# A change to a kernel

A Trainium2 kernel in raw Bass for eight cores. Each change is traced through the code before it is run; then its result is given, and at the end why.

## The reference

~~~python
import jax, jax.numpy as jnp
from jax import lax
import numpy as np
D_MODEL = 1024
BATCH = 4
SEQ = 8192
DEPTH = 2
CHUNK = 64
N_EVEN = (DEPTH + 1) // 2
N_ODD = DEPTH // 2
A_WIDTH = D_MODEL // 2
A_HEADS = 4
A_HEAD_DIM = A_WIDTH // A_HEADS
A_BLOCK = 128
B_WIDTH = D_MODEL // 2
POOL_WINDOWS = (2, 4, 8, 16)
B_GROUPS = len(POOL_WINDOWS)
B_GROUP_DIM = B_WIDTH // B_GROUPS
EVEN_IN = 2 * A_WIDTH + B_WIDTH
EVEN_MIX = A_WIDTH + B_WIDTH
C_WIDTH = D_MODEL // 2
C_KERNEL = 31
D_WIDTH = D_MODEL // 2
D_KERNEL = 3
ODD_IN = 2 * C_WIDTH + 3 * D_WIDTH
ODD_MIX = C_WIDTH + D_WIDTH
D_FF = -(-8 * D_MODEL // (3 * 256)) * 256
EPS = 1e-6
kernel_name = "hybrid_gmlp_pool_conformer_shortconv_trunk"
def rmsnorm(x, g):
    xf = x.astype(jnp.float32)
    y = xf * lax.rsqrt(jnp.mean(xf * xf, axis=-1, keepdims=True) + EPS)
    return (y * g.astype(jnp.float32)).astype(x.dtype)
def layernorm(x, g, b):
    xf = x.astype(jnp.float32)
    mu = jnp.mean(xf, axis=-1, keepdims=True)
    var = jnp.mean(jnp.square(xf - mu), axis=-1, keepdims=True)
    y = (xf - mu) * lax.rsqrt(var + EPS)
    return (y * g.astype(jnp.float32) + b.astype(jnp.float32)).astype(x.dtype)
def causal_depthwise_conv(x, w):
    k, c = w.shape
    return lax.conv_general_dilated(
        x, w[:, None, :].astype(x.dtype), window_strides=(1,), padding=[(k - 1, 0)],
        dimension_numbers=("NWC", "WIO", "NWC"), feature_group_count=c)
def mixer_a(u, v, w_s, b_s, ln_g, ln_b):
    bsz, s, _ = u.shape
    v = layernorm(v, ln_g, ln_b).reshape(bsz, s // A_BLOCK, A_BLOCK, A_HEADS, A_HEAD_DIM)
    pos = jnp.arange(A_BLOCK)
    mask = (pos[:, None] // CHUNK) >= (pos[None, :] // CHUNK)
    w = jnp.where(mask[None], w_s, jnp.zeros_like(w_s))
    sv = jnp.einsum("hij,bnjhd->bnihd", w, v) + b_s.T[None, None, :, :, None]
    return u * sv.reshape(bsz, s, A_WIDTH)
def mixer_b(x, w_pool, scale):
    bsz, s, _ = x.shape
    xf = x.astype(jnp.float32)
    csum = jnp.cumsum(xf, axis=1)
    t = jnp.arange(s)
    outs = []
    for gi, win in enumerate(POOL_WINDOWS):
        sl = slice(gi * B_GROUP_DIM, (gi + 1) * B_GROUP_DIM)
        cg = csum[..., sl]
        shifted = jnp.pad(cg, ((0, 0), (win, 0), (0, 0)))[:, :s]
        cnt = jnp.minimum(t + 1, win).astype(jnp.float32)[None, :, None]
        outs.append((cg - shifted) / cnt - xf[..., sl])
    pooled = jnp.stack(outs, axis=2).astype(x.dtype)
    y = jnp.einsum("bsgc,gcd->bsgd", pooled, w_pool).reshape(bsz, s, B_WIDTH)
    return y * scale
def mixer_c(a, g, w_dw, b_dw, ln_g, ln_b):
    h = a * jax.nn.sigmoid(g)
    h = causal_depthwise_conv(h, w_dw) + b_dw
    h = layernorm(h, ln_g, ln_b)
    return jax.nn.silu(h)
def mixer_d(bg, cg, xin, w_dw):
    return bg * causal_depthwise_conv(cg * xin, w_dw)
def swiglu(h, wg, wu, wd):
    return (jax.nn.silu(h @ wg) * (h @ wu)) @ wd
def setup_inputs(seed: int = 0) -> dict:
    key = jax.random.key(seed)
    ks = jax.random.split(key, 24)
    f = jnp.float32
    def nrm(k, shape, fan_in):
        return jax.random.normal(k, shape, f) * (fan_in ** -0.5)
    def gain(k, shape):
        return jnp.ones(shape, f) + 0.02 * jax.random.normal(k, shape, f)
    def small(k, shape):
        return 0.02 * jax.random.normal(k, shape, f)
    return {
        "x": jax.random.normal(ks[0], (BATCH, SEQ, D_MODEL), f),
        "even_w_in": nrm(ks[1], (N_EVEN, D_MODEL, EVEN_IN), D_MODEL),
        "even_w_out": nrm(ks[2], (N_EVEN, EVEN_MIX, D_MODEL), EVEN_MIX),
        "a_w_s": nrm(ks[3], (N_EVEN, A_HEADS, A_BLOCK, A_BLOCK), A_BLOCK),
        "a_b_s": gain(ks[4], (N_EVEN, A_HEADS, A_BLOCK)),
        "a_ln_g": gain(ks[5], (N_EVEN, A_WIDTH)),
        "a_ln_b": small(ks[6], (N_EVEN, A_WIDTH)),
        "b_w_pool": nrm(ks[7], (N_EVEN, B_GROUPS, B_GROUP_DIM, B_GROUP_DIM), B_GROUP_DIM),
        "b_scale": gain(ks[8], (N_EVEN, B_WIDTH)),
        "odd_w_in": nrm(ks[9], (N_ODD, D_MODEL, ODD_IN), D_MODEL),
        "odd_w_out": nrm(ks[10], (N_ODD, ODD_MIX, D_MODEL), ODD_MIX),
        "c_w_dw": nrm(ks[11], (N_ODD, C_KERNEL, C_WIDTH), C_KERNEL),
        "c_b_dw": small(ks[12], (N_ODD, C_WIDTH)),
        "c_ln_g": gain(ks[13], (N_ODD, C_WIDTH)),
        "c_ln_b": small(ks[14], (N_ODD, C_WIDTH)),
        "d_w_dw": nrm(ks[15], (N_ODD, D_KERNEL, D_WIDTH), D_KERNEL),
        "norm_mix_g": gain(ks[16], (DEPTH, D_MODEL)),
        "norm_ffn_g": gain(ks[17], (DEPTH, D_MODEL)),
        "ffn_w_gate": nrm(ks[18], (DEPTH, D_MODEL, D_FF), D_MODEL),
        "ffn_w_up": nrm(ks[19], (DEPTH, D_MODEL, D_FF), D_MODEL),
        "ffn_w_down": nrm(ks[20], (DEPTH, D_FF, D_MODEL), D_FF),
        "final_norm_g": gain(ks[21], (D_MODEL,)),
    }
def reference(x, even_w_in, even_w_out, a_w_s, a_b_s, a_ln_g, a_ln_b, b_w_pool, b_scale,
              odd_w_in, odd_w_out, c_w_dw, c_b_dw, c_ln_g, c_ln_b, d_w_dw,
              norm_mix_g, norm_ffn_g, ffn_w_gate, ffn_w_up, ffn_w_down, final_norm_g):
    h = x
    for layer in range(DEPTH):
        hn = rmsnorm(h, norm_mix_g[layer])
        if layer % 2 == 0:
            e = layer // 2
            z = hn @ even_w_in[e]
            za = jax.nn.gelu(z[..., :2 * A_WIDTH])
            u, v = za[..., :A_WIDTH], za[..., A_WIDTH:]
            zb = z[..., 2 * A_WIDTH:]
            ya = mixer_a(u, v, a_w_s[e], a_b_s[e], a_ln_g[e], a_ln_b[e])
            yb = mixer_b(zb, b_w_pool[e], b_scale[e])
            h = h + jnp.concatenate([ya, yb], axis=-1) @ even_w_out[e]
        else:
            o = layer // 2
            z = hn @ odd_w_in[o]
            ca = z[..., :C_WIDTH]
            cgt = z[..., C_WIDTH:2 * C_WIDTH]
            off = 2 * C_WIDTH
            dbg = z[..., off:off + D_WIDTH]
            dcg = z[..., off + D_WIDTH:off + 2 * D_WIDTH]
            dxin = z[..., off + 2 * D_WIDTH:]
            yc = mixer_c(ca, cgt, c_w_dw[o], c_b_dw[o], c_ln_g[o], c_ln_b[o])
            yd = mixer_d(dbg, dcg, dxin, d_w_dw[o])
            h = h + jnp.concatenate([yc, yd], axis=-1) @ odd_w_out[o]
        h = h + swiglu(rmsnorm(h, norm_ffn_g[layer]), ffn_w_gate[layer], ffn_w_up[layer],
                       ffn_w_down[layer])
    return rmsnorm(h, final_norm_g)
~~~

## The kernel

This version passes the check below. Parts that the changes do not touch are left out, as marked.

~~~python
import numpy as np
from contextlib import ExitStack
import concourse.bass as bass
import concourse.mybir as mybir
from concourse.bass_utils import run_bass_kernel_spmd
F32 = mybir.dt.float32
BF16 = mybir.dt.bfloat16
AF = mybir.ActivationFunctionType
ALU = mybir.AluOpType
NCORES = 8
BATCH = 4
SEQ = 8192
D = 1024
DFF = 2816
KC = D // 128
FC = DFF // 128
T = 512
EPS = 1e-6
POOL_WINDOWS = (2, 4, 8, 16)
CK = 31
DK = 3
SLOT = 4096
# ... lines 23 to 28 stand in the diff
    ENG = ("pe", "act", "dve", "pool", "sp")
    def __init__(self):
        self.ops = []
        self.last_w = {}
# ... lines 33 to 35 left out
    def _add(self, eng, fn, reads, writes, is_dma=False, dsem=None):
# ... lines 37 to 72 left out
    def pe(self, fn, reads=(), writes=()):
        return self._add("pe", fn, reads, writes)
    def act(self, fn, reads=(), writes=()):
        return self._add("act", fn, reads, writes)
    def dve(self, fn, reads=(), writes=()):
        return self._add("dve", fn, reads, writes)
    def pool(self, fn, reads=(), writes=()):
        return self._add("pool", fn, reads, writes)
    def dma(self, eng, fn, dsem, reads=(), writes=()):
        return self._add(eng, fn, reads, writes, is_dma=True, dsem=dsem)
    def raw_wait(self, eng, dsem, value):
        op = self._add(eng, None, (), ())
        op.rawwait = (dsem, value)
        return op
# ... lines 87 to 112 left out
    def emit(self, eng_name, eng, esem, dsems, final_waits=()):
        waited = {}
        for op, lst in zip(self.ops, self.need):
# ... lines 116 to 118 left out
            for d in lst:
                if d.is_dma:
                    key = ("d", d.dsem)
# ... lines 122 to 127 left out
            for key, val in req.items():
                if waited.get(key, 0) >= val:
                    continue
                waited[key] = val
                sem = dsems[key[1]] if key[0] == "d" else esem[key[1]]
                eng.wait_ge(sem, val)
            if op.rawwait is not None:
# ... lines 135 to 141 left out
        for key, val in final_waits:
            sem = dsems[key[1]] if key[0] == "d" else esem[key[1]]
            eng.wait_ge(sem, val)
def build_nc(tpc):
    order = {"u": [], "g": []}
# ... lines 147 to 157 stand in the diff
    NBLK = T // 128
    nrows = 128 + tpc
    nc = bass.Bass("TRN2", target_bir_lowering=False)
# ... lines 161 to 173 stand in the diff
    avec_d = din("avec", [128, 12])
    bsbc_d = din("bsbc", [128, 512])
    wpool_d = din("wpool", [128, 512])
    pgen_d = din("pgen", [128, 512])
    pfirst_d = din("pfirst", [128, 512])
    pprev_d = din("pprev", [128, 64])
    cw_d = din("cw", [128, 4 * CK])
    dw_d = din("dw", [128, 4 * DK])
    cvec_d = din("cvec", [128, 12])
    ident_d = din("ident", [128, 128])
    out_d = nc.dram_tensor("out", [tpc, D], F32, kind="ExternalOutput")
    P = Prog()
    es = ExitStack()
    def sb(name, shape, dt):
        return es.enter_context(nc.sbuf_tensor("sb_" + name, list(shape), dt))
    ident = sb("ident", [128, 128], BF16)
# ... lines 190 to 192 left out
    avec = sb("avec", [128, 12], F32)
    Bc = sb("Bc", [128, 4, 128], F32)
    wpool = sb("wpoolb", [128, 4, 128], BF16)
    pgen = sb("pgenb", [128, 4, 128], BF16)
    pfirst = sb("pfirstb", [128, 4, 128], BF16)
    pprev = sb("pprevb", [128, 4, 16], BF16)
    cw = sb("cw", [128, 4 * CK], F32)
    dw = sb("dw", [128, 4 * DK], F32)
# ... lines 201 to 207 stand in the diff
    mixE = sb("mixE", [128, KC, W], BF16)
# ... lines 209 to 214 stand in the diff
    NF = 10
    Fall = sb("Fall", [128, NF, W], F32)
    Fp = [Fall[:, i, :] for i in range(NF)]
    acc = sb("acc", [128, 4, T], F32)
    gbuf = [sb(f"g{i}", [128, D], F32) for i in range(2)]
    stats = sb("stats", [128, 6 * 8], F32)
    mv = sb("mv", [128, 2 * 8], F32)
    rsd = sb("rsd", [128, 24], F32)
    wring = [sb(f"wr{i}", [128, SLOT], BF16) for i in range(NSLOT)]
# ... lines 224 to 226 left out
    def next_bank():
        while bank_ctr[0] % 8 in held:
            bank_ctr[0] += 1
        b = bank_ctr[0] % 8
        bank_ctr[0] += 1
# ... lines 232 to 238 stand in the diff
        return ("F", i)
    def cload(dst_ap, src_ap, key):
        P.dma("sp", lambda e, d=dst_ap, s=src_ap: e.dma_start(out=d, in_=s), "c", writes=[key])
    def ccast(dst_ap, src_ap, key, sem="cc"):
        P.dma("pool", lambda e, d=dst_ap, s=src_ap: e.dma_start(out=d, in_=s), sem, writes=[key])
    def load_rows(dst, r0, n, keys):
        s = keys[0][1] * NBLK + keys[0][2]
        P.dma("sp", lambda e, d=dst, r=r0, n=n: e.dma_start(out=d, in_=x_d.ap()[r:r + n, :]), f"x{s}", writes=keys)
    def hkeys(buf, blk):
        return [("h", buf, blk, 0), ("h", buf, blk, 1)]
    def load_tile(t):
        for b in range(NBLK):
            load_rows(hb[t % 3][:, b, :], 128 + t * T + b * 128, 128, hkeys(t % 3, b))
    units = order["u"] if order is not None else []
    kept = {}
    unit_pos = [0]
    released = [0]
    issued = [0]
    uses = {}
# ... lines 258 to 296 stand in the diff
        pos = unit_pos[0]
        unit_pos[0] += 1
        seen["u"].append(u)
        s = pos % NSLOT
        lookahead()
        parts = unit_src(u)
# ... lines 303 to 314 stand in the diff
        lookahead()
        flush_g()
    def mm(out, lhsT, rhs, start, stop, reads, bank):
        P.pe(lambda e: e.matmul(out, lhsT, rhs, start=start, stop=stop), reads=reads, writes=[("ps", bank)])
# ... lines 319 to 336 left out
    def prefetch_g():
        g_want[0] += 1
    def flush_g():
        while g_want[0] > 0:
            g_want[0] -= 1
            if g_next[0] < len(g_seq):
                gi = g_seq[g_next[0]]
                g_next[0] += 1
                gq.append((gi, load_g(gi)))
    hn_ctr = [0]
    rs_ctr = [0]
    def rstd_from(var_ap, np_, key, out_col):
        P.pool(lambda e: e.tensor_tensor(out=rsd[0:np_, out_col:out_col + 1], in0=var_ap, in1=small[0:np_, 0:1],
                                         op=ALU.add), reads=[key, "small"], writes=[("rsd", out_col)])
# ... lines 351 to 377 stand in the diff
    def colsA(b):
        return slice(0, 32) if b == "halo" else slice(32 + b * 128, 32 + (b + 1) * 128)
    def segs_of(t):
        return [(0, 272), (272, W)] if t == 0 else [(32, W)]
    def esegs(t):
        return [(0, T)] if t == 1 else segs_of(t)
# ... lines 384 to 387 left out
    def ekeys(t, sg=None):
# ... lines 389 to 395 left out
    def blocks_of(t):
        return (["halo"] if t == 0 else []) + list(range(NBLK))
# ... lines 398 to 422 left out
    HALO32 = hb[2][0:32, 1, :]
# ... lines 424 to 431 left out
    def norm_tasks(t, gi):
        gs = next_g(gi)
        todo = []
        for b in (list(range(NBLK)) if gi == 3 else blocks_of(t)):
            hap, keys, np_ = h_of(t, b)
# ... lines 437 to 444 stand in the diff
                dst = [(actT[:, 0:KC, 0:128], 0, 128, [("act", k) for k in range(KC)]),
                       (hA[:, :, 0:32], 96, 32, [("A", "halo")])]
            elif gi < 2 and t == 1:
                dst = [(hB[:, :, ecols(1, b)], 0, np_, [("B", b)])]
            else:
                dst = [(hA[:, :, colsA(b)], 0, np_, [("A", b)])]
            def trans(np_=np_, box=box, dst=dst):
                norm_transpose(box[0], np_, dst)
            todo.append((scale, trans))
        return todo
    def pipelined(todo, between=None, ahead=2):
# ... lines 456 to 458 left out
        for i in range(n):
            if i + ahead < n:
                todo[i + ahead][0]()
            todo[i][1]()
            if between is not None:
                between(i)
# ... lines 465 to 483 stand in the diff
        for k in range(KC):
            mm(psb[bk][:, 0:n], view[:, k, oc * 128:(oc + 1) * 128], rhs[:, k, seg[0]:seg[1]], k == 0, k == KC - 1,
               wk + rkeys, bk)
        return bk, psb[bk][:, 0:n]
    zb_ctr = [0]
    def e_tm(t, b, view, wk):
        bk = next_bank()
        for k in range(KC):
            if b == "halo":
                lhsT, rk = actT[:, k, 0:128], [("act", k)]
            else:
                lhsT, rk = esrc(t)[:, k, ecols(t, b)], ekey(t, b)
# ... lines 496 to 501 stand in the diff
        st_ctr[0] += 1
        vt = 4 + i % 2
        va, vk = vn_of(t, b)
        P.act(lambda e: e.activation(out=Fp[vt][:, 0:512], in_=psb[bk][:], func=AF.Gelu_apprx_tanh),
              reads=[("ps", bk)], writes=[kF(vt)])
        P.dve(lambda e: e.bn_stats(out=stats[:, 6 * i:6 * i + 6], in_=Fp[vt][:, 0:512]),
              reads=[kF(vt)], writes=[("stats", i)])
# ... lines 509 to 517 stand in the diff
            for sg in esegs(t):
                bk, p = proj_fm(view, wk, oc, esrc(t), ekeys(t, sg), sg)
                P.act(lambda e, p=p, oc=oc, sg=sg: e.activation(out=ua[:, oc, sg[0]:sg[1]], in_=p, func=AF.Gelu_apprx_tanh),
                      reads=[("ps", bk)], writes=[uk[oc]])
    def spatial(t, b):
        va, vk = vn_of(t, b)
        ua, uk = ugate(t)
        c0, n = (96, 32) if b == "halo" else (0, 128)
        bk = next_bank()
# ... lines 527 to 541 left out
        bk = next_bank()
# ... lines 543 to 556 left out
    def even_z(t, b, view, wk):
        bk = e_tm(t, b, view, wk)
# ... lines 559 to 564 left out
        pend.append((t, b, cur, prev))
    def pool_rest():
        if pend:
# ... lines 568 to 575 stand in the diff
                mm(psb[bk][:, 0:n], wpool[:, g, :], mix[:, 4 + g, sg[0]:sg[1]], True, True, ["wpool", key], bk)
                P.act(lambda e, g=g, bk=bk, sg=sg, n=n: e.activation(out=mix[:, 4 + g, sg[0]:sg[1]], in_=psb[bk][:, 0:n],
                                                                     func=AF.Copy, scale=avec[:, 8 + g:9 + g]),
                      reads=[("ps", bk), "avec"], writes=[key])
    U_V, U_U, U_Z = (("kn", "in0", None, c, 512) for c in (512, 0, 1024))
    def in_even(ts, first=None):
        (view,), wk = use(U_V)
        for t in ts:
            if first is not None:
                first(t, view, wk)
# ... lines 586 to 591 stand in the diff
            even_u(t, view, wk)
            for b in blocks_of(t):
                spatial(t, b)
        done()
        (view,), wk = use(U_Z)
        for t in ts:
            for b in blocks_of(t):
                even_z(t, b, view, wk)
# ... lines 600 to 616 stand in the diff
                                        in1=hap[:, half * 512:(half + 1) * 512], op=ALU.add),
              reads=[("ps", bk), keys[half]], writes=[keys[half]])
    def out_block(t, b, half, view, wk, mix, cols, mkeys):
        bk = next_bank()
        np_ = 32 if b == "halo" else 128
        for k in range(KC):
# ... lines 623 to 635 stand in the diff
        st = 8 + fc % 2
        for sg, (bg, pg), (bu, pu) in zip(segs, gs, us):
            P.act(lambda e, pg=pg, st=st, sg=sg: e.activation(out=Fp[st][:, sg[0]:sg[1]], in_=pg, func=AF.Silu),
                  reads=[("ps", bg)], writes=[kF(st)])
# ... lines 640 to 642 left out
    def ffn_up(ts, lead, js=range(6), hook=None):
        for j in js:
# ... lines 645 to 652 left out
            for t in ts:
                for oc in range(4 if j < 5 else 2):
                    fc = j * 4 + oc
                    if lead == 0:
                        dst, off, dk = act_home(t, fc)
                        up_step(vg, wg, vu, wu, oc, fc, esrc(t), lambda sg, t=t: ekeys(t, sg), esegs(t), dst, off, dk)
                    else:
                        up_step(vg, wg, vu, wu, oc, fc, hB, lambda sg: B_KEYS, [(0, T)], actT[:, fc, :], 32, [("act", fc)])
# ... lines 661 to 667 stand in the diff
            if lead == 0:
                home, off, keys = act_home(t, k)
                c = colsA(b)
                return home[:, c.start - 32 + off:c.stop - 32 + off] if t == 1 else home[:, c], keys
            return actT[:, k, colsA(b)], [("act", k)]
        if each is not None:
            views = []
# ... lines 675 to 689 left out
        for pi, (k0, k1) in enumerate(KPARTS):
            (view,), wk = use(("down", lead, half, k0, k1))
            for k in range(k0, k1):
                for b, bk in zip(blocks, bks):
                    np_ = 32 if b == "halo" else 128
                    ap, keys = lhs(k, b)
# ... lines 696 to 700 left out
        for b, bk in zip(blocks, bks):
            add_residual(t, b, half, bk, 32 if b == "halo" else 128)
    bg = []
    def pump(n):
# ... lines 705 to 717 stand in the diff
            for sg in segs:
                b1, p1 = proj_fm(v_a, wa, c, hA, ak, sg)
                b2, p2 = proj_fm(v_g, wg, c, hA, ak, sg)
                st = 8 + c % 2
                P.act(lambda e, p2=p2, st=st, sg=sg: e.activation(out=Fp[st][:, sg[0]:sg[1]], in_=p2, func=AF.Sigmoid),
                      reads=[("ps", b2)], writes=[kF(st)])
# ... lines 724 to 745 stand in the diff
            r = c % 2
            if t > 0:
                P.act(lambda e, c=c, r=r: e.activation(out=pb[:, r, 30:32], in_=pcar[:, c, :], func=AF.Copy),
                      reads=[("pcar", c)], writes=[("pb", r)])
# ... lines 750 to 758 left out
            at = Fp[c][:, 0:T]
# ... lines 760 to 762 left out
            for j in range(1, DK):
                P.dve(lambda e, c=c, r=r, j=j, at=at: e.scalar_tensor_tensor(
                    out=at, in0=pb[:, r, 30 + j:30 + j + T], scalar=dw[:, c * DK + j:c * DK + j + 1], in1=at,
                    op0=ALU.mult, op1=ALU.add),
# ... lines 767 to 780 stand in the diff
            P.act(lambda e, c=c: e.activation(out=hB[:, c, :], in_=acc[:, c, :], func=AF.Copy),
                  reads=[("acc", c)], writes=B_KEYS)
            P.act(lambda e, c=c: e.activation(out=hB[:, 4 + c, :], in_=acc[:, c, :], func=AF.Square),
                  reads=[("acc", c)], writes=B_KEYS)
    def ln_rest():
        b1 = next_bank()
        for c in range(4):
            mm(psb[b1][:], ones[:], hB[:, c, :], c == 0, c == 3, ["ones"] + B_KEYS, b1)
        b2 = next_bank()
        for c in range(4):
            mm(psb[b2][:], ones[:], hB[:, 4 + c, :], c == 0, c == 3, ["ones"] + B_KEYS, b2)
        mean, msq, var, rstd = (Fp[i][:, 0:T] for i in (4, 5, 6, 7))
        P.dve(lambda e: e.tensor_scalar(out=mean, in0=psb[b1][:], scalar1=1.0 / 512, scalar2=None, op0=ALU.mult),
              reads=[("ps", b1)], writes=[kF(4)])
        P.dve(lambda e: e.tensor_tensor(out=msq, in0=mean, in1=mean, op=ALU.mult), reads=[kF(4)], writes=[kF(5)])
        P.dve(lambda e: e.scalar_tensor_tensor(out=var, in0=psb[b2][:], scalar=1.0 / 512, in1=msq, op0=ALU.mult,
                                               op1=ALU.subtract),
              reads=[("ps", b2), kF(5)], writes=[kF(6)])
        P.act(lambda e: e.activation(out=msq, in_=var, func=AF.Sqrt, bias=small[:, 0:1]),
              reads=[kF(6), "small"], writes=[kF(5)])
        P.dve(lambda e: e.reciprocal(out=rstd, in_=msq), reads=[kF(5)], writes=[kF(7)])
        for c in range(4):
            t1 = c % 2
            ft = Fp[t1][:, 0:T]
            P.dve(lambda e, c=c, ft=ft: e.tensor_tensor(out=ft, in0=acc[:, c, :], in1=mean, op=ALU.subtract),
                  reads=[("acc", c), kF(4)], writes=[kF(t1)])
            P.dve(lambda e, ft=ft: e.tensor_tensor(out=ft, in0=ft, in1=rstd, op=ALU.mult),
                  reads=[kF(t1), kF(7)], writes=[kF(t1)])
            P.act(lambda e, c=c, ft=ft: e.activation(out=mixO[:, c, :], in_=ft, func=AF.Silu, scale=cvec[:, 4 + c:5 + c],
                                                     bias=cvec[:, 8 + c:9 + c]),
                  reads=[kF(t1), "cvec"], writes=[("mO", c)])
    ost_ctr = [0]
    def final_out(t, stages=None):
        gs = next_g(4)
        def one(b):
            hap, keys, _ = h_of(t, b)
            norm_scale(hap, keys, 128, gs, hap, keys)
            s = ost_ctr[0] % 4
            ost_ctr[0] += 1
            r0 = t * T + b * 128
            P.dma("pool", lambda e, hap=hap, r0=r0: e.dma_start(out=out_d.ap()[r0:r0 + 128, :], in_=hap), f"ost{s}",
                  reads=keys, writes=[("out", t, b)])
# ... lines 823 to 829 left out
    P.pool(lambda e: e.memset(small[:, 0:1], EPS), writes=["small"])
    P.pool(lambda e: e.memset(small[:, 1:2], -0.5), writes=["small"])
    P.dve(lambda e: e.memset(ones[:], 1.0), writes=["ones"])
# ... lines 833 to 857 stand in the diff
        for h in range(4):
            P.dve(lambda e, h=h: e.tensor_tensor(out=Fp[8][:, h * 128:(h + 1) * 128], in0=Fp[8][:, h * 128:(h + 1) * 128],
                                                 in1=Fp[9][:, 0:128], op=ALU.mult),
# ... lines 861 to 871 left out
    def run(todo):
        while todo:
            todo.pop(0)()
# ... lines 875 to 922 stand in the diff
            ffn_up([i + 1], 0, range(6) if i else range(JOINT + 1, 6), hook=lambda t, fc: pump(3 if i else 7))
            pump(len(bg))
            ln_copies()
            ffn_down(i + 1, 0, 0)
# ... lines 927 to 941 stand in the diff
                tasks[b][0]()
                if b > 0:
                    tasks[b - 1][1]()
# ... lines 945 to 947 left out
        pre = []
# ... lines 949 to 956 left out
        if i + 2 < NT:
            in_even([i + 2])
            def mid(pi):
                if pi == 0:
                    pool_rest()
                    pool_map(i + 2)
# ... lines 963 to 975 stand in the diff
    P.finalize()
    finals = [(("d", f"ost{s}"), P.dma_tot.get(f"ost{s}", 0)) for s in range(4)]
    if order is None:
        es.close()
        return None
    with nc.Block() as block:
        @block.sync
        def _(e):
            P.emit("sp", e, esem, dsems)
# ... lines 985 to 1013 left out
def kernel(x, even_w_in, even_w_out, a_w_s, a_b_s, a_ln_g, a_ln_b, b_w_pool, b_scale,
# ... lines 1015 to 1018 left out
    B, S, _ = x.shape
# ... lines 1020 to 1033 left out
    avec = np.ascontiguousarray(np.concatenate([chunkvec(np.asarray(a_ln_g, f)[0]), chunkvec(np.asarray(a_ln_b, f)[0]),
                                                chunkvec(np.asarray(b_scale, f)[0])], axis=1))
    wpool = np.ascontiguousarray(np.transpose(np.asarray(b_w_pool, f)[0], (1, 0, 2)).reshape(128, 512))
    pgen, pprev = _pool_mats(False)
    pprev = np.ascontiguousarray(pprev.reshape(128, 4, 128)[:, :, 0:16].reshape(128, 64))
    pfirst_seq, _ = _pool_mats(True)
    cw = np.ascontiguousarray(np.transpose(np.asarray(c_w_dw, f)[0].reshape(CK, 4, 128), (2, 1, 0)).reshape(128, 4 * CK))
    dw = np.ascontiguousarray(np.transpose(np.asarray(d_w_dw, f)[0].reshape(DK, 4, 128), (2, 1, 0)).reshape(128, 4 * DK))
# ... lines 1042 to 1055 stand in the diff
    }
    in_maps = []
    for core in range(NCORES):
        b = core // cps
# ... lines 1060 to 1076 left out
~~~

## The check

Each version is built for the chip and then run in the instruction-level simulator with its race detector on. The run must end, and the outputs must be finite and agree with the reference within bounds. A version can fail by a data race, a semaphore race, a deadlock, NaN or inf, wrong values, a read of memory that it has not written, or a refusal by the build. The simulator fills memory that was never written with NaN and refuses most reads of bytes that still belong to an earlier tile.

## Change 1, to the kernel above

~~~diff
--- before.py
+++ after.py
@@ -23,6 +23,19 @@
 NSLOT = 5
 W = T + 32
 JOINT = 2
+KPARTS = ((0, 8), (8, 15), (15, 22))
+def _weight_units():
+    out = []
+    for name, n in (("in0", 1536), ("out0", D), ("in1", 2560), ("out1", D)):
+        out += [("kn", name, None, c, 512) for c in range(0, n, 512)]
+    for lead in range(2):
+        for c in range(0, 2560, 512):
+            out += [("kn", "gate", lead, c, 512), ("kn", "up", lead, c, 512)]
+        out.append(("gu", lead))
+        out += [("down", lead, half, k0, k1) for half in range(2) for k0, k1 in KPARTS]
+    return out
+UNITS = _weight_units()
+UNIT_AT = {u: i for i, u in enumerate(UNITS)}
 class Op:
     __slots__ = ("eng", "fn", "is_dma", "dsem", "dcount", "deps", "signal", "sigidx", "idx", "rawwait")
 class Prog:
@@ -147,11 +160,22 @@
     _build(tpc, None, order)
     return _build(tpc, order, {"u": [], "g": []})
 def _keep_use(u):
-    if u == ("kn", "in1") + u[2:] or u == ("kn", "out1") + u[2:]:
+    if u[1] in ("in0", "out0"):
+        return 0
+    if u[1] == "out1":
         return 2
-    if u[1] in ("in0", "out0") or (u[1] in ("gate", "up") and u[2] == 0 and u[3] < JOINT * 512):
-        return 0
-    return 1
+    if u[1] == "in1":
+        return 2 if u[3] < 1024 else 3
+    if u[0] == "down":
+        if u[1] == 0:
+            return 1 + u[2]
+        return {0: 1, 8: 2, 15: 3}[u[3]]
+    if u[0] == "gu":
+        return 1 + u[1]
+    j = u[3] // 512
+    if u[2] == 0:
+        return 0 if j < JOINT else 1
+    return 1 + (2 * j + (u[1] == "up")) % 3
 def _build(tpc, order, seen):
     assert tpc % T == 0
     NT = tpc // T
@@ -161,13 +185,7 @@
     def din(name, shape, dt=F32):
         return nc.dram_tensor(name, list(shape), dt, kind="ExternalInput")
     x_d = din("x", [nrows, D])
-    w_in0_d = din("w_in0", [D, 1536])
-    w_out0_d = din("w_out0", [D, D])
-    w_in1_d = din("w_in1", [D, 2560])
-    w_out1_d = din("w_out1", [D, D])
-    w_gate_d = din("w_gate", [2, D, DFF])
-    w_up_d = din("w_up", [2, D, DFF])
-    w_down_d = din("w_down", [2, DFF, D])
+    w_d = din("w_units", [len(UNITS), 128, SLOT])
     grow_d = din("grow", [5, 128, D])
     wsT_d = din("wsT", [128, 512])
     maskT_d = din("maskT", [128, 128])
@@ -201,7 +219,6 @@
     cvec = sb("cvec", [128, 12], F32)
     hb = [sb(f"h{i}", [128, NBLK, D], F32) for i in range(3)]
     NHN = 4
-    hnt = [sb(f"hnt{i}", [128, D], BF16) for i in range(NHN)]
     hA = sb("hA", [128, KC, W], BF16)
     hB = sb("hB", [128, KC, T], BF16)
     actT = sb("actT", [128, FC, W], BF16)
@@ -209,6 +226,8 @@
     mixO = sb("mixO", [128, KC, T], BF16)
     hc = sb("hc", [128, 4, W], BF16)
     pb = sb("pb", [128, 2, W], BF16)
+    hnt = [sb(f"hnt{i}", [128, D], BF16) for i in range(NHN)]
+    hnt.append(pb[:].rearrange("p r w -> p (r w)")[:, 0:D])
     pcar = sb("pcar", [128, 4, 2], BF16)
     pooled = mixE[:, 4:8, :]
     zbt = [sb(f"zbt{i}", [128, 512], BF16) for i in range(3)]
@@ -232,7 +251,7 @@
         return b
     esem = {e: es.enter_context(nc.semaphore(f"sem_{e}")) for e in ("pe", "act", "dve", "pool")}
     dsem_names = ["c", "cc", "ci", "g0", "g1"] + [f"x{i}" for i in range(3 * NBLK)] + [f"ost{i}" for i in range(4)]
-    dsem_names += [f"{k}{i}" for i in range(NSLOT) for k in ("w", "v", "k", "l")]
+    dsem_names += [f"{k}{i}" for i in range(NSLOT) for k in ("w", "k", "l")]
     dsems = {n: es.enter_context(nc.semaphore(f"dsem_{n}")) for n in dsem_names}
     P.group_sems = {"c", "cc"}
     def kF(i):
@@ -258,39 +277,27 @@
     def unit_src(u):
         kind = u[0]
         if kind == "kn":
-            _, d, lead, col0, ncols = u
-            src = {"in0": w_in0_d, "out0": w_out0_d, "in1": w_in1_d, "out1": w_out1_d,
-                   "gate": w_gate_d, "up": w_up_d}[d].ap()
-            if lead is not None:
-                src = src[lead]
-            return [(0, 8, ncols, src[:, col0:col0 + ncols].rearrange("(k p) n -> p k n", p=128))]
+            return [(0, KC, u[4])]
         if kind == "gu":
-            _, lead = u
-            out = []
-            for n, src in ((0, w_gate_d), (1, w_up_d)):
-                out.append((n * 2048, 8, 256, src.ap()[lead][:, 2560:2816].rearrange("(k p) n -> p k n", p=128)))
-            return out
-        _, lead, half, k0, k1 = u
-        src = w_down_d.ap()[lead][k0 * 128:k1 * 128, half * 512:(half + 1) * 512]
-        return [(0, k1 - k0, 512, src.rearrange("(k p) n -> p k n", p=128))]
+            return [(0, KC, 256), (2048, KC, 256)]
+        return [(0, u[4] - u[3], 512)]
     def issue_load(pos):
         if order is None or pos >= len(units):
             return
         u = units[pos]
         s = pos % NSLOT
         parts = unit_src(u)
-        total = sum(k * n for _, k, n, _ in parts)
+        total = sum(k * n for _, k, n in parts)
         n_before = units[:pos].count(u)
         if u in kept and kept[u][1] <= n_before:
             P.dma("sp", lambda e, d=wring[s][:, 0:total], a=kept[u][0]: e.dma_start(out=d, in_=a.ap()), f"l{s}",
                   reads=[("kept", u)], writes=[("w", s, 0), ("w", s, 1)])
             return
-        for i, (off, k, n, src) in enumerate(parts):
-            dst = wring[s][:, off:off + k * n].rearrange("p (k n) -> p k n", k=k)
-            keys = [("w", s, i)] if len(parts) > 1 else [("w", s, 0), ("w", s, 1)]
-            P.dma("pool", lambda e, d=dst, a=src: e.dma_start(out=d, in_=a), f"{'wv'[i]}{s}", writes=keys)
+        P.dma("pool", lambda e, d=wring[s][:, 0:total], a=w_d.ap()[UNIT_AT[u]][:, 0:total]: e.dma_start(out=d, in_=a),
+              f"w{s}", writes=[("w", s, 0), ("w", s, 1)])
+    hold = []
     def lookahead():
-        while issued[0] < released[0] + NSLOT:
+        while not hold and issued[0] < released[0] + NSLOT:
             issue_load(issued[0])
             issued[0] += 1
     def use(u):
@@ -303,12 +310,12 @@
         nth = uses.get(u, 0)
         uses[u] = nth + 1
         if nth == _keep_use(u) and units.count(u) > nth + 1:
-            total = sum(k * n for _, k, n, _ in parts)
+            total = sum(k * n for _, k, n in parts)
             kt = nc.dram_tensor(f"kept{len(kept)}", [128, total], BF16, kind="Internal")
             kept[u] = (kt, nth + 1)
             P.dma("sp", lambda e, d=kt, a=wring[s][:, 0:total]: e.dma_start(out=d.ap(), in_=a), f"k{s}",
                   reads=[("w", s, 0), ("w", s, 1)], writes=[("kept", u)])
-        views = [wring[s][:, off:off + k * n].rearrange("p (k n) -> p k n", k=k) for off, k, n, _ in parts]
+        views = [wring[s][:, off:off + k * n].rearrange("p (k n) -> p k n", k=k) for off, k, n in parts]
         return views, [("w", s, 0), ("w", s, 1)]
     def done(n=1):
         released[0] += n
@@ -351,27 +358,30 @@
         P.pool(lambda e: e.tensor_tensor(out=rsd[0:np_, out_col:out_col + 1], in0=rsd[0:np_, out_col:out_col + 1],
                                          in1=small[0:np_, 1:2], op=ALU.pow),
                reads=[("rsd", out_col), "small"], writes=[("rsd", out_col)])
-    def norm_scale(hap, keys, np_, gs, dst, dkeys):
-        s = hn_ctr[0] % NHN
+    def hnkeys(s):
+        return [("hnt", s)] if s < NHN else [("pb", 0), ("pb", 1)]
+    def norm_scale(hap, keys, np_, gs, dst, dkeys, slot=None):
+        s = hn_ctr[0] % NHN if slot is None else slot
         r = rs_ctr[0] % 8
         rs_ctr[0] += 1
         junk = hnt[s]
         P.act(lambda e: e.activation(out=junk[0:np_, :], in_=hap, func=AF.Square, scale=1.0 / 32,
                                      accum_out=rsd[0:np_, 8 + r:9 + r]),
-              reads=keys, writes=[("hnt", s), ("ss", r)])
+              reads=keys, writes=hnkeys(s) + [("ss", r)])
         rstd_from(rsd[0:np_, 8 + r:9 + r], np_, ("ss", r), r)
         P.dve(lambda e: e.scalar_tensor_tensor(out=dst if dst is not None else junk[0:np_, :], in0=hap,
                                                scalar=rsd[0:np_, r:r + 1], in1=gbuf[gs][0:np_, :],
                                                op0=ALU.mult, op1=ALU.mult),
-              reads=keys + [("rsd", r), ("g", gs)], writes=dkeys if dst is not None else [("hnt", s)])
-        hn_ctr[0] += 1
+              reads=keys + [("rsd", r), ("g", gs)], writes=dkeys if dst is not None else hnkeys(s))
+        if slot is None:
+            hn_ctr[0] += 1
         return s
     def norm_transpose(s, np_, dsts):
         bk = next_bank()
         pt = psb[bk][:].bitcast(BF16).rearrange("p (c t) -> p c t", c=KC)
         for c in range(KC):
             P.pe(lambda e, c=c: e.transpose(pt[:, c, 0:np_], hnt[s][0:np_, c * 128:(c + 1) * 128], ident[0:np_, 0:np_]),
-                 reads=[("hnt", s), "ident"], writes=[("ps", bk)])
+                 reads=hnkeys(s) + ["ident"], writes=[("ps", bk)])
         for ap, c0, n, keys in dsts:
             P.act(lambda e, ap=ap, c0=c0, n=n: e.activation(out=ap, in_=pt[:, :, c0:c0 + n], func=AF.Copy),
                   reads=[("ps", bk)], writes=keys)
@@ -437,8 +447,9 @@
             if gi == 0 and b == "halo":
                 hap, keys, np_ = HALO128, hkeys(2, 0), 128
             box = []
-            def scale(hap=hap, keys=keys, np_=np_, box=box):
-                box.append(norm_scale(hap, keys, np_, gs, None, None))
+            slot = NHN if b == "halo" and gi > 0 else None
+            def scale(hap=hap, keys=keys, np_=np_, box=box, slot=slot):
+                box.append(norm_scale(hap, keys, np_, gs, None, None, slot))
             if gi == 3:
                 dst = [(hB[:, :, b * 128:(b + 1) * 128], 0, np_, [("B", b)])]
             elif gi == 0 and b == "halo":
@@ -465,19 +476,10 @@
         prefetch_g()
     def split_norm(t, gi):
         todo = norm_tasks(t, gi)
-        for i, (scale, trans) in enumerate(todo):
-            if i >= NHN:
-                break
+        for scale, trans in todo:
             scale()
         prefetch_g()
-        later = []
-        for i, (scale, trans) in enumerate(todo):
-            def one(i=i, trans=trans):
-                trans()
-                if i + NHN < len(todo):
-                    todo[i + NHN][0]()
-            later.append(one)
-        return later
+        return [trans for scale, trans in todo]
     def proj_fm(view, wk, oc, rhs, rkeys, seg):
         bk = next_bank()
         n = seg[1] - seg[0]
@@ -496,6 +498,7 @@
             mm(psb[bk][:], lhsT, view[:, k, :], k == 0, k == KC - 1, wk + rk, bk)
         return bk
     st_ctr = [0]
+    v_pend = []
     def even_v(t, b, view, wk):
         bk = e_tm(t, b, view, wk)
         i = st_ctr[0] % 8
@@ -509,9 +512,13 @@
         P.dve(lambda e: e.bn_aggr(out=mv[:, 2 * i:2 * i + 2], in_=stats[:, 6 * i:6 * i + 6]),
               reads=[("stats", i)], writes=[("mv", i)])
         rstd_from(mv[:, 2 * i + 1:2 * i + 2], 128, ("mv", i), 16 + i)
-        P.dve(lambda e: e.tensor_scalar(out=va, in0=Fp[vt][:, 0:512], scalar1=mv[:, 2 * i:2 * i + 1],
-                                        scalar2=rsd[:, 16 + i:17 + i], op0=ALU.subtract, op1=ALU.mult),
-              reads=[kF(vt), ("mv", i), ("rsd", 16 + i)], writes=vk)
+        v_rest()
+        v_pend.append(lambda: P.dve(lambda e: e.tensor_scalar(
+            out=va, in0=Fp[vt][:, 0:512], scalar1=mv[:, 2 * i:2 * i + 1], scalar2=rsd[:, 16 + i:17 + i],
+            op0=ALU.subtract, op1=ALU.mult), reads=[kF(vt), ("mv", i), ("rsd", 16 + i)], writes=vk))
+    def v_rest():
+        while v_pend:
+            v_pend.pop(0)()
     def even_u(t, view, wk):
         ua, uk = ugate(t)
         for oc in range(4):
@@ -568,8 +575,8 @@
             pooling(*pend.pop())
     def pool_map(t):
         mix = emix(t)
-        for g in range(4):
-            for sg in esegs(t):
+        for sg in esegs(t):
+            for g in range(4):
                 bk = next_bank()
                 n = sg[1] - sg[0]
                 key = poolkey(t, g)
@@ -586,6 +593,7 @@
             else:
                 for b in blocks_of(t):
                     even_v(t, b, view, wk)
+        v_rest()
         done()
         (view,), wk = use(U_U)
         for t in ts:
@@ -600,17 +608,23 @@
         done()
     def emix_keys(t, b):
         return gatekeys(t, b) + [poolkey(t, g) for g in range(4)]
+    def both_halves(name):
+        views = []
+        for half in range(2):
+            (view,), wk = use(("kn", name, None, half * 512, 512))
+            views.append((view, wk))
+        return views
     def out_even(ts, before=None, after=None):
-        for half in range(2):
-            (view,), wk = use(("kn", "out0", None, half * 512, 512))
-            for t in ts:
-                if half == 0 and before is not None:
-                    before(t)
-                for b in blocks_of(t):
+        views = both_halves("out0")
+        for t in ts:
+            if before is not None:
+                before(t)
+            for b in blocks_of(t):
+                for half, (view, wk) in enumerate(views):
                     out_block(t, b, half, view, wk, emix(t), ecols(t, b), emix_keys(t, b))
-                if half == 1 and after is not None:
-                    after(t)
-            done()
+                if after is not None:
+                    after(t, b)
+        done(2)
     def add_residual(t, b, half, bk, np_):
         hap, keys, _ = h_of(t, b)
         P.dve(lambda e: e.tensor_tensor(out=hap[:, half * 512:(half + 1) * 512], in0=psb[bk][0:np_, :],
@@ -623,13 +637,13 @@
             mm(psb[bk][0:np_, :], mix[:, k, cols], view[:, k, :], k == 0, k == KC - 1, wk + mkeys, bk)
         add_residual(t, b, half, bk, np_)
     def out_odd(t, after=None):
-        for half in range(2):
-            (view,), wk = use(("kn", "out1", None, half * 512, 512))
-            for b in range(NBLK):
+        views = both_halves("out1")
+        for b in range(NBLK):
+            for half, (view, wk) in enumerate(views):
                 out_block(t, b, half, view, wk, mixO, slice(b * 128, (b + 1) * 128), MO_KEYS)
-                if half == 1 and after is not None:
-                    after(b)
-            done()
+            if after is not None:
+                after(b)
+        done(2)
     def up_step(view_g, wg, view_u, wu, oc, fc, rhs, rkeys, segs, dst, off, dkeys):
         gs = [proj_fm(view_g, wg, oc, rhs, rkeys(sg), sg) for sg in segs]
         us = [proj_fm(view_u, wu, oc, rhs, rkeys(sg), sg) for sg in segs]
@@ -661,7 +675,6 @@
                     if hook is not None:
                         hook(t, fc)
             done(nun)
-    KPARTS = ((0, 8), (8, 15), (15, 22))
     def ffn_down(t, lead, half, mid=None, each=None):
         blocks = blocks_of(t) if lead == 0 else list(range(NBLK))
         def lhs(k, b):
@@ -705,13 +718,30 @@
         for _ in range(n):
             if bg:
                 bg.pop(0)()
-    def in_odd(t, np_cx=4):
+    def in_odd(t, rate, late=()):
+        late = list(late)
         segs = segs_of(t)
         ak = akeys(t)
         if t > 0:
             for c in range(4):
                 P.act(lambda e, c=c: e.activation(out=hc[:, c, 0:32], in_=hc[:, c, T:W], func=AF.Copy),
                       reads=[("hc", c)], writes=[("hc", c)])
+        def taps(cs):
+            for j in range(CK):
+                for c in cs:
+                    def tap(c=c, j=j):
+                        at = acc[:, c, :]
+                        col = cw[:, c * CK + j:c * CK + j + 1]
+                        src = hc[:, c, 2 + j:2 + j + T]
+                        if j == 0:
+                            P.dve(lambda e: e.tensor_scalar(out=at, in0=src, scalar1=col, scalar2=cvec[:, c:c + 1],
+                                                            op0=ALU.mult, op1=ALU.add),
+                                  reads=[("hc", c), "cw", "cvec"], writes=[("acc", c)])
+                        else:
+                            P.dve(lambda e: e.scalar_tensor_tensor(out=at, in0=src, scalar=col, in1=at,
+                                                                   op0=ALU.mult, op1=ALU.add),
+                                  reads=[("hc", c), "cw", ("acc", c)], writes=[("acc", c)])
+                    bg.append(tap)
         (v_a,), wa = use(("kn", "in1", None, 0, 512))
         (v_g,), wg = use(("kn", "in1", None, 512, 512))
         for c in range(4):
@@ -724,22 +754,10 @@
                 P.dve(lambda e, p1=p1, st=st, c=c, sg=sg: e.tensor_tensor(out=hc[:, c, sg[0]:sg[1]], in0=p1,
                                                                           in1=Fp[st][:, sg[0]:sg[1]], op=ALU.mult),
                       reads=[("ps", b1), kF(st)], writes=[("hc", c)])
+            if c % 2:
+                taps((c - 1, c))
+            pump(rate[0])
         done(2)
-        for j in range(CK):
-            for c in range(4):
-                def tap(c=c, j=j):
-                    at = acc[:, c, :]
-                    col = cw[:, c * CK + j:c * CK + j + 1]
-                    src = hc[:, c, 2 + j:2 + j + T]
-                    if j == 0:
-                        P.dve(lambda e: e.tensor_scalar(out=at, in0=src, scalar1=col, scalar2=cvec[:, c:c + 1],
-                                                        op0=ALU.mult, op1=ALU.add),
-                              reads=[("hc", c), "cw", "cvec"], writes=[("acc", c)])
-                    else:
-                        P.dve(lambda e: e.scalar_tensor_tensor(out=at, in0=src, scalar=col, in1=at,
-                                                               op0=ALU.mult, op1=ALU.add),
-                              reads=[("hc", c), "cw", ("acc", c)], writes=[("acc", c)])
-                bg.append(tap)
         (v_c,), wc = use(("kn", "in1", None, 1536, 512))
         (v_x,), wx = use(("kn", "in1", None, 2048, 512))
         for c in range(4):
@@ -767,14 +785,18 @@
                     reads=[("pb", r), "dw", kF(c)], writes=[kF(c)])
             P.act(lambda e, c=c, r=r: e.activation(out=pcar[:, c, :], in_=pb[:, r, T + 30:W], func=AF.Copy),
                   reads=[("pb", r)], writes=[("pcar", c)])
-            pump(np_cx)
+            pump(rate[1])
+            if c > 1 and late:
+                late.pop(0)()
         done(2)
         (v_b,), wb = use(("kn", "in1", None, 1024, 512))
         for c in range(4):
             bk, p = proj_fm(v_b, wb, c, hA, ak[-NBLK:], (32, W))
             P.dve(lambda e, p=p, c=c: e.tensor_tensor(out=mixO[:, 4 + c, :], in0=p, in1=Fp[c][:, 0:T], op=ALU.mult),
                   reads=[("ps", bk), kF(c)], writes=[("mO", 4 + c)])
-            pump(2)
+            pump(rate[2])
+            if late:
+                late.pop(0)()
         done()
     def ln_copies():
         for c in range(4):
@@ -833,25 +855,29 @@
     load_rows(HALO128, 0, 128, hkeys(2, 0))
     prefetch_g()
     flush_g()
-    ccast(ident[:], ident_d.ap(), "ident", "ci")
     issue_load(0)
     issued[0] = 1
+    ccast(ident[:], ident_d.ap(), "ident", "ci")
     load_tile(0)
-    for dst, src, key in ((wpool, wpool_d, "wpool"), (pgen, pgen_d, "pgen"), (pfirst, pfirst_d, "pfirst"),
-                          (pprev, pprev_d, "pprev")):
-        ccast(dst[:].rearrange("p g d -> p (g d)"), src.ap(), key)
-    lookahead()
-    load_rows(HALO32, 96, 32, hkeys(2, 1))
-    cload(avec[:], avec_d.ap(), "avec")
-    cload(Fp[8][:, 0:512], wsT_d.ap(), kF(8))
-    cload(Fp[9][:, 0:128], maskT_d.ap(), kF(9))
-    cload(Fp[7][:, 0:512], bsbc_d.ap(), kF(7))
-    cload(cw[:], cw_d.ap(), "cw")
-    cload(dw[:], dw_d.ap(), "dw")
-    cload(cvec[:], cvec_d.ap(), "cvec")
-    load_tile(1)
-    prefetch_g()
-    flush_g()
+    hold.append(1)
+    def start_rest():
+        hold.clear()
+        for dst, src, key in ((wpool, wpool_d, "wpool"), (pgen, pgen_d, "pgen"), (pfirst, pfirst_d, "pfirst"),
+                              (pprev, pprev_d, "pprev")):
+            ccast(dst[:].rearrange("p g d -> p (g d)"), src.ap(), key)
+        lookahead()
+        P.raw_wait("sp", "w0", 16)
+        load_tile(1)
+        load_rows(HALO32, 96, 32, hkeys(2, 1))
+        cload(avec[:], avec_d.ap(), "avec")
+        cload(Fp[8][:, 0:512], wsT_d.ap(), kF(8))
+        cload(Fp[9][:, 0:128], maskT_d.ap(), kF(9))
+        cload(Fp[7][:, 0:512], bsbc_d.ap(), kF(7))
+        cload(cw[:], cw_d.ap(), "cw")
+        cload(dw[:], dw_d.ap(), "dw")
+        cload(cvec[:], cvec_d.ap(), "cvec")
+        prefetch_g()
+        flush_g()
     def prepare_spatial():
         onesf = Fp[6][:, 0:128]
         P.dve(lambda e: e.memset(onesf, 1.0), writes=[kF(6)])
@@ -875,48 +901,55 @@
     def first_v(t, view, wk):
         blocks = blocks_of(t)
         def between(i):
+            if t == 0 and i == 0:
+                start_rest()
             if i > 0:
                 even_v(t, blocks[i - 1], view, wk)
         pipelined(norm_tasks(t, 0), between)
         even_v(t, blocks[-1], view, wk)
-        if t == 0:
+        if t == 1:
+            v_rest()
             prepare_spatial()
     in_even([0, 1], first_v)
-    pre = []
-    def after_out(t):
-        if t == 0:
-            pre.extend(split_norm(0, 1))
-        else:
-            run(pre)
-            pre.extend(split_norm(1, 1))
+    norm1 = {}
     def before_out(t):
         if t == 0:
             pool_rest()
         pool_map(t)
+        norm1[t] = norm_tasks(t, 1)
+    pre = []
+    def after_out(t, b):
+        if t == 1:
+            if b == 0:
+                norm1[0][0][1]()
+            norm1[0][b + 1][1]()
+        norm1[t][blocks_of(t).index(b)][0]()
+        if t == 1 and b in (0, 3):
+            prefetch_g()
     out_even([0, 1], before_out, after_out)
+    pre = [x[1] for x in norm1[1]]
     def first_hook(t, fc):
-        if t == 0 and pre:
+        if t == 0 and pre and fc > 0:
             pre.pop(0)()
+            if fc == 3:
+                run(pre)
     ffn_up([0, 1], 0, range(JOINT), first_hook)
     ffn_up([0], 0, range(JOINT, 6))
     ffn_down(0, 0, 0)
-    todo = []
     tasks = norm_tasks(0, 2)
     def each(b):
         i = blocks_of(0).index(b)
-        if i < NHN:
-            tasks[i][0]()
+        tasks[i][0]()
         if i >= 2:
             tasks[i - 2][1]()
     ffn_down(0, 0, 1, each=each)
-    tasks[NHN][0]()
     prefetch_g()
-    todo = [t[1] for t in tasks[3:]]
+    todo = [x[1] for x in tasks[3:]]
     def norm2_hook(t, fc):
         if todo:
             todo.pop(0)()
     ffn_up([1], 0, range(JOINT, JOINT + 1), norm2_hook)
-    in_odd(0, 6)
+    in_odd(0, (4, 4, 3))
     for i in range(NT):
         nxt = i + 1 < NT
         if nxt:
@@ -927,15 +960,16 @@
             ln_rest()
             ffn_down(i + 1, 0, 1)
             todo = split_norm(i + 1, 2)
-            out_odd(i)
-            run(todo)
+            def after_odd(b):
+                if b < 3:
+                    todo.pop(0)()
+                if b == 2:
+                    run(todo)
+            out_odd(i, after_odd)
             if i + 2 < NT:
                 load_tile(i + 2)
-            todo = split_norm(i, 3)
-            in_odd(i + 1)
-            run(todo)
+            in_odd(i + 1, (3, 1, 1), split_norm(i, 3))
         else:
-            ln_rest()
             final_out(i - 1)
             tasks = norm_tasks(i, 3)
             def last_odd(b):
@@ -963,13 +997,17 @@
             ffn_down(i, 1, 0, mid=mid)
             out_even([i + 2])
             todo = split_norm(i + 2, 1)
-            ffn_down(i, 1, 1)
-            run(todo)
+            def mid1(pi):
+                if pi == 0:
+                    todo.pop(0)()
+                elif pi == 1:
+                    run(todo)
+            ffn_down(i, 1, 1, mid=mid1)
             final_out(i)
         elif nxt:
             ffn_down(i, 1, 0, mid=lambda pi: pump(len(bg)))
             ln_copies()
-            ffn_down(i, 1, 1)
+            ffn_down(i, 1, 1, mid=lambda pi: ln_rest() if pi == 0 else None)
         else:
             ffn_down(i, 1, 0)
             final_out(i, lambda each: ffn_down(i, 1, 1, each=each))
@@ -1042,14 +1080,24 @@
     cvec = np.concatenate([chunkvec(np.asarray(c_b_dw, f)[0]), chunkvec(np.asarray(c_ln_g, f)[0]),
                            chunkvec(np.asarray(c_ln_b, f)[0])], axis=1)
     ident = np.eye(128, dtype=f)
+    named = {"in0": np.asarray(even_w_in, f)[0], "out0": np.asarray(even_w_out, f)[0],
+             "in1": np.asarray(odd_w_in, f)[0], "out1": np.asarray(odd_w_out, f)[0]}
+    gate, up, down = np.asarray(ffn_w_gate, f), np.asarray(ffn_w_up, f), np.asarray(ffn_w_down, f)
+    def rows(w):
+        k = w.shape[0] // 128
+        return w.reshape(k, 128, w.shape[1]).transpose(1, 0, 2).reshape(128, -1)
+    w_units = np.zeros((len(UNITS), 128, SLOT), f)
+    for i, u in enumerate(UNITS):
+        if u[0] == "kn":
+            w = gate[u[2]] if u[1] == "gate" else up[u[2]] if u[1] == "up" else named[u[1]]
+            w_units[i] = rows(w[:, u[3]:u[3] + u[4]])
+        elif u[0] == "gu":
+            w_units[i] = np.concatenate([rows(gate[u[1]][:, 2560:]), rows(up[u[1]][:, 2560:])], axis=1)
+        else:
+            r = rows(down[u[1]][u[3] * 128:u[4] * 128, u[2] * 512:(u[2] + 1) * 512])
+            w_units[i, :, :r.shape[1]] = r
     shared = {
-        "w_in0": np.ascontiguousarray(np.asarray(even_w_in, f)[0]),
-        "w_out0": np.ascontiguousarray(np.asarray(even_w_out, f)[0]),
-        "w_in1": np.ascontiguousarray(np.asarray(odd_w_in, f)[0]),
-        "w_out1": np.ascontiguousarray(np.asarray(odd_w_out, f)[0]),
-        "w_gate": np.ascontiguousarray(np.asarray(ffn_w_gate, f)),
-        "w_up": np.ascontiguousarray(np.asarray(ffn_w_up, f)),
-        "w_down": np.ascontiguousarray(np.asarray(ffn_w_down, f)),
+        "w_units": w_units,
         "grow": grow, "wsT": wsT, "maskT": maskT, "bsbc": bsbc, "avec": avec,
         "wpool": wpool, "pgen": pgen, "pprev": pprev, "cw": cw, "dw": dw,
         "cvec": np.ascontiguousarray(cvec), "ident": ident,
~~~

### Trace

1. The hunks in order.
- Globals: `KPARTS`, `_weight_units()`, `UNITS`, `UNIT_AT`.
- `_keep_use`: new use indices for storing bf16 copies.
- Inputs: seven weight tensors become `w_units` [46, 128, 4096].
- SBUF: `hnt` moves after `pb`, and a fifth entry views `pb`.
- Semaphores: `v{i}` dropped.
- `unit_src`, `issue_load`, `use`: 3-tuples, one DMA per unit on `w{s}`, plus `hold`.
- Norm: `hnkeys`, `slot`; halo norms with gi > 0 use slot 4. `split_norm` scales everything first.
- `even_v`: the last DVE op is deferred through `v_pend`.
- `pool_map`: loops swapped.
- `out_even`, `out_odd`: both halves held, block outermost.
- `in_odd`: taps queued per channel pair, `rate`, `late`.
- Start: `start_rest`, with a raw wait on `w0`; `prepare_spatial` moved to t = 1.
- Main loop: transposes interleaved, last `ln_rest` moved into a `mid`.
- Host: packing of `w_units`.

2. Unit table. in0 gives 3, out0 2, in1 5, out1 2, so 12. Each lead gives 10 + 1 + 6 = 17, so 46 in all. `U_V` = ("kn","in0",None,512,512) is in the table, as are the out0/out1 tuples from `both_halves` and the down tuples from `KPARTS`. The removed local `KPARTS` is replaced by the global. The exact gate/up tuple in `ffn_up` is in left-out lines; `_keep_use` already took column `u[3]` there.

3. Layout. `rows` maps w[k*128+p, n] to row p, column k*n_cols+n. The view is `"p (k n) -> p k n"`, the same order. For gu, gate fills 8*256 = 2048 columns and up begins at 2048, matching `(2048, KC, 256)`. Down has 8 or 7 chunks of 512: 4096 or 3584 columns; `[:, 0:total]` reads exactly those. The DMA casts fp32 to bf16 from the pool queue, which the Trainium skill's DMA page requires for casts.

4. Does one key pair per unit lose an order? Every load writes ("w",s,0) and ("w",s,1), and readers receive both. A second load on `w{s}` waits for readers that waited for the first, so two loads do not share `w{s}` in flight. A kept load needs `kept[u][1] <= n_before` and reads ("kept", u). If lookahead issues an occurrence before registration, it takes the fp32 source: right data either way.

5. `_keep_use` on each tuple kind: for down and gu, `u[1]` is 0 or 1, so neither string test matches. The dictionary for lead 1 covers k0 = 0, 8, 15. No KeyError.

6. Start. The pool queue gets load 0, then ident. `hold.append(1)` leaves issued = 1. `use(U_V)` calls `lookahead`, which does nothing. In `first_v(0)`, scales 0 and 1, scale 2, transpose 0, then `start_rest` clears the hold and issues positions 1 to 4. No earlier instruction uses those units.

7. Can `P.raw_wait("sp", "w0", 16)` hang or be a semaphore race? Load 0 is earlier on pool and needs nothing from sp's later queue. The next increment of `w0` is position 5, after `done()` for U_V. U_V is read for t = 1, whose rows come from `load_tile(1)`, issued by sp behind this wait. So the second set of increments is ordered after the wait. The rawwait emission is left out; `finals` passes `dma_tot` straight to `wait_ge`, and 16 is one full DMA.

8. Are the constants in time? wsT, mask and bsbc go to Fp[8], Fp[9], Fp[7]. Before its call of `prepare_spatial`, `first_v` uses Fp[4] and Fp[5] only. `prepare_spatial` is added at the end of t = 1, after the cloads, before any `spatial`. The group semaphores c and cc have no load behind a consumer of that group. HALO32 is first needed in `out_even`.

9. g buffers. Loads 1 and 2 come from the start and `start_rest`; 3 and 4 are asked for by the two `pipelined` calls, 3 flushed by the `next_g` of t = 1 and 4 at `done()`. `before_out(0)` takes 3, `before_out(1)` takes 4. Load 5 is asked for at t = 1, b = 0, when all tile-0 scales are in; load 6 at b = 3, after the last tile-1 scale. Both flush at `done(2)`. The counts agree.

10. Does slot 4 get overwritten while live? `pb` has 2*544 = 1088 elements, D = 1024 fits, contiguous. Writers and readers name ("pb",0) and ("pb",1), the keys of `in_odd`. Halo norm 1: scaled in `out_even` t = 0, transposed at t = 1, b = 0. Halo norm 2: scaled by `each("halo")`, transposed at i = 2, before `in_odd(0)`. Could tile 1's `act_home` be in `pb`? Those values must survive `in_odd(0)`, which writes `pb`, so a passing kernel cannot keep them there. For t = 0 `in_odd` refills `pb` over segments (0,272) and (272,W). The other aliases are left out.

11. The four ordinary slots. Nine gi-0 scales leave `hn_ctr` = 9. Tile 0 norm 1 takes 1, 2, 3, 0. At t = 1, b = 0 block 0's slot 1 is transposed, then tile 1's block 0 scales into slot 1; b = 3 ends with slot 0 likewise. `first_hook` pops at fc = 1, 2, 3 and runs the rest at 3, so hB is complete before tile 1's first `up_step`, which comes after tile 0's oc = 3. Norm 2: halo in slot 4, four blocks in four slots, transposes 0 to 2 in `each`, 3 and 4 in the hook; `tasks[3:]` has two entries. Closed.

12. `v_pend`. Call i+1 flushes call i's op before call i+2 rewrites the same Fp[4 + i%2]. `i`, `vt`, `va` are per-call locals. `v_rest()` runs before `prepare_spatial` and before `spatial`.

13. `both_halves` holds two of five slots, then `done(2)`. `out_block` per block has unchanged operands, and a block's norm scale follows both residual halves. `pool_map` only permutes independent (g, segment) pairs.

14. Taps. c = 1 queues channels 0 and 1 after their hc writes, c = 3 the others; j stays ascending per channel. `pump(len(bg))` drains before `ln_copies`, and before the next `in_odd` shifts hc.

15. `late` has four transposes into hB: popped at c = 2, 3 of the second loop and c = 0, 1 of the third. Nothing in `in_odd` reads hB. `after_odd` pops at b = 0, 1, 2 and then runs the fourth, before `in_odd(i+1)` reads hA and before `split_norm(i, 3)` reuses slots.

16. `mid1` and the moved `ln_rest`. Do they take PSUM banks that `ffn_down` accumulates in? Lead 1 uses four banks; `next_bank` skips `held`, and the earlier `mid` already called `pool_map` there. The lines adding to `held` are left out. `mid1` writes hA, while lead-1 down reads actT. `ln_rest` reads acc and hB after `ln_copies`, and writes Fp[0..7] and mixO[0..3]; `out_odd(i)` is finished and Fp[0..3] were consumed in `in_odd`. The last iteration drops its `ln_rest`, so each tile has exactly one.

17. Space: no tile is added, only a view. Semaphores fall by five.

18. Weighing. No step leaves a fault. The riskiest access is the halo norm result in `pb`; `hnkeys`, returning both pb keys for write and transpose alike, closes it. Residual risk lies in left-out rawwait emission and aliases. The forecast is that this version passes.

Verdict before the run: it passes the check (chance of passing: 86 in 100).

### Result

The version passed the check.

## Why change 1 passed

A near version gave wrong values:

~~~text
output 0 (4, 8192, 1024): relative error 2.439e-01 (under 2e-2 is asked for); farthest at (2, 4155, 386): -1.6939632892608643 for 2.0600266456604004
~~~

From that version to this one:

~~~diff
--- before.py
+++ after.py
@@ -920,12 +920,11 @@
     pre = []
     def after_out(t, b):
+        if t == 1:
+            if b == 0:
+                norm1[0][0][1]()
+            norm1[0][b + 1][1]()
         norm1[t][blocks_of(t).index(b)][0]()
-        if t == 1 and b == 0:
+        if t == 1 and b in (0, 3):
             prefetch_g()
-        if t == 1:
-            norm1[0][b][1]()
-            if b == 3:
-                norm1[0][4][1]()
-                prefetch_g()
     out_even([0, 1], before_out, after_out)
     pre = [x[1] for x in norm1[1]]
~~~

The tightest point is the reuse of the four `hnt` slots between the two tiles of `out_even`. Nine gi-0 norms leave `hn_ctr` at 9. The halo takes slot 4 (`NHN`), so tile 0's blocks 0 to 3 take slots 1, 2, 3, 0, and tile 1's blocks take the same four in the same order.

This version calls `norm1[0][b + 1][1]()` before `norm1[t][blocks_of(t).index(b)][0]()`, so tile 0's block b is transposed before its slot is rewritten. The near version scaled first and then transposed index b of `norm1[0]`, which is the halo at b = 0 and block b - 1 after that, with index 4 (block 3) added at b = 3. Tile 1's block 0 entered slot 1 while tile 0's block 0 still waited there, and so for all four blocks. Tile 0's feed-forward thus received tile 1's normalised rows.

`hnkeys` orders the accesses as they are written in the program, so that mistake shows as finite wrong values, not a race. The message fits: position 4155 is row 59 of the second half of 8192, so likely block 0 of a core's tile 0. The rule comes from the code: a ring slot's last reader must be recorded before its next writer.

The trace in hindsight. The forecast was right. Step 11 decided it: "block 0's slot 1 is transposed, then tile 1's block 0 scales into slot 1". That is the order which the near version reversed. Step 18 ranked the halo row in `pb` as riskiest, but the near run points to the ordinary slots.

Step 16 is false in "writes Fp[0..7]": `ln_rest` writes Fp[0], Fp[1] and Fp[4] to Fp[7], six of them.

Step 7 (emission of the raw wait), step 10 (aliases of `pb`) and step 16 (held banks) rested on left-out lines; the pass shows no failure from them in the simulator. A run on a chip: not run.

To carry over. When norm scales of one tile are interleaved with pending transposes of another over a rotating set of buffers, write out the slot of each call and check that each slot's transpose is recorded before the next scale into it; dependency keys preserve a wrong program order.
